# A change to a kernel

A Trainium2 kernel in raw Bass. Each change is traced through the code before it is run; then its result is given, and at the end why.

## The inputs

From the reference program:

~~~python
D_MODEL = 2048
BATCH = 1
SEQ = 128
DEPTH = 2
DEC_BATCH = 1
DEC_SEQ = 512
PAST_LEN = 128
GRID_W = 64
EPS = 1e-6
CHUNK = 64
Q_BLOCK = 128
H_A = 4
DK_A = 128
DV_A = 128
W_A = H_A * DV_A
CONV_K = 5
H_B = 8
Q_LORA = 512
KV_LORA = 256
NOPE_DIM = 128
ROPE_DIM = 64
AXIS_ROPE = ROPE_DIM // 2
DV_B = 128
W_B = H_B * DV_B
ROPE_THETA = 10000.0
SM_SCALE = (NOPE_DIM + ROPE_DIM) ** -0.5
H_C = 4
DK_C = 128
DV_C = 128
W_C = H_C * DV_C
MIX_W = W_A + W_B + W_C
SPLIT_SIZES = (H_A * DK_A, H_A * DK_A, W_A, W_A, 2 * H_A, 2 * H_A,
               Q_LORA, KV_LORA, ROPE_DIM, W_B,
               H_C * DK_C, H_C * DK_C, W_C, W_C, W_C, 2 * H_C, 2 * H_C)
N_IN = sum(SPLIT_SIZES)
kernel_name = 'hybrid_gdn_mla_mlstm_diffusion_step'
~~~

The reference program's inputs, by name, type and shape:

~~~text
x_prompt: float32 [1, 128, 2048]
x_sample: float32 [1, 512, 2048]
cache_mla_ckv: float32 [1, 2, 128, 256]
cache_mla_krope: float32 [1, 2, 128, 64]
state_gdn: float32 [1, 2, 2, 4, 128, 128]
state_mlstm_c: float32 [1, 2, 2, 4, 128, 128]
state_mlstm_n: float32 [1, 2, 2, 4, 128]
state_mlstm_m: float32 [1, 2, 2, 4]
c: float32 [1, 2048]
c_ctx: float32 [2048]
w_ada: float32 [2, 2048, 6144]
b_ada: float32 [2, 6144]
g_pre: float32 [2, 2048]
g_post: float32 [2, 2048]
w_in: float32 [2, 2048, 6496]
gdn_conv: float32 [2, 5, 1536]
gdn_a_log: float32 [2, 2, 4]
gdn_dt_bias: float32 [2, 2, 4]
gdn_norm: float32 [2, 128]
mla_q_norm: float32 [2, 512]
mla_kv_norm: float32 [2, 256]
mla_w_uq: float32 [2, 512, 1536]
mla_w_ukv: float32 [2, 256, 2048]
mlstm_b_i: float32 [2, 2, 4]
mlstm_b_f: float32 [2, 2, 4]
mlstm_norm: float32 [2, 128]
w_out: float32 [2, 2048, 2048]
~~~

## The kernel

This version passes the check below. Parts that the changes do not touch are left out, as marked.

~~~python
import itertools
import math
from contextlib import ExitStack
import numpy as np
import concourse.bass as bass
from concourse import mybir
F32 = mybir.dt.float32
F32R = mybir.dt.float32r
F16 = mybir.dt.float16
ACT = mybir.ActivationFunctionType
ALU = mybir.AluOpType
AX = mybir.AxisListType.X
P = 128
DEPTH, D_MODEL, CTX, LAT = 2, 2048, 128, 512
# ... lines 15 to 18 left out
KT = D_MODEL // P
# ... lines 20 to 22 left out
KEYS = TOK + PAST
# ... lines 24 to 28 left out
STATE_W = P + 2
# ... lines 30 to 35 left out
ADA_TILES = ADA_COLS // P
ADA_FIRST = (0, 2, 1, 3)
ADA_SLOTS = 4
ROW_GROUPS = 4
COND_W = P // ROW_GROUPS
# ... lines 41 to 50 stand in the diff
CELLS = 8
PIECE = 2
PARTS = 2 * CELLS // PIECE
# ... lines 54 to 68 stand in the diff
C_BLOCK_ID = C_BLOCK + ROW_GROUPS
C_WIDTH = C_BLOCK_ID + P // ROW_GROUPS
PRM = {}
_at = 0
for _n, _w in (("g_pre", 16), ("g_post", 16), ("conv", 12 * CONV_K), ("gdn_norm", 1),
               ("q_norm", 4), ("kv_norm", 2), ("mlstm_norm", 1), ("gates", 4)):
    PRM[_n] = _at
    _at += _w
PRM_WIDTH = _at
class Stage:
    def __init__(self, name, sems, passed, book):
        self.name, self.sems, self.passed = name, sems, passed
        self.book = book.setdefault(name, {e: {} for e in sems})
        self.total = {e: self.book[e].get("", 1) for e in sems}
    def body(self, me, eng, turn):
        return Body(self, me, eng, turn)
class Body:
    def __init__(self, stage, me, eng, turn):
        self.stage, self.me, self.eng, self.n = stage, me, eng, 0
        self.base = {e: 0 if turn is None else int(turn * stage.total[e]) for e in stage.sems}
        self.seen = {}
# ... lines 90 to 100 left out
    def wait(self, who, label):
        n = self.stage.book[who].get(label, 1)
        if self.seen.get(who, 0) < n:
            self.seen[who] = n
            self.eng.wait_ge(self.stage.sems[who], self.value(who, n))
    def note(self):
        self.stage.book[self.me][""] = self.n
    def leave(self):
        self.note()
        self.eng.sem_inc(self.stage.passed, 1)
    def end(self):
# ... lines 112 to 115 left out
        self.eng.sem_inc(self.stage.passed, 1)
def build(nc, io, book):
    ctx = ExitStack()
    with ctx:
        def sb(name, shape, dt=F32):
            return ctx.enter_context(nc.sbuf_tensor(name, shape, dt))
        def ps(name, shape):
            return ctx.enter_context(nc.psum_tensor(name, shape, F32))
        def sem(name):
            return ctx.enter_context(nc.semaphore(name))
        def stage(name, engines="pe act dve"):
            return Stage(name, {e: sem(f"{name}_{e}_steps") for e in engines.split()}, sem(f"{name}_passed"), book)
        h_hi = sb("h_hi", [P, KT, TOK], F32R)
# ... lines 129 to 136 stand in the diff
        W = sb("work", [P, 17, TOK])
        con = sb("constants", [P, C_WIDTH])
        lvl = sb("level_masks", [P, 2, LEVELS, P], F16)
        prm = sb("parameters", [P, PRM_WIDTH])
        cond = sb("cond", [P, KT, COND_W])
        mod = sb("mod", [P, 4 * KT, 2])
        mul = sb("mul", [P, KT, 2])
        cond_t = mul
        tokc = sb("token_columns", [P, 7, TILES, 8])
        colt = sb("column_temps", [P, 12, TILES])
        hcw = sb("head_conv", [P, 3, CONV_K])
        state = sb("state", [P, 2, 2 * STATE_W])
        mxs = sb("row_sums", [P, 4, TILES])
        mprev = sb("m_prev", [8, 2, TILES])
        m0 = sb("m0", [8, 1])
        mout = sb("m_out", [8, 2])
        cst = sb("small_constants", [P, 3])
        pj = [ps(f"projection{i}", [P, 2, 512]) for i in range(2)]
        wa = ps("wa", [P, 1024])
        wb = ps("wb", [P, 1024])
# ... lines 157 to 159 left out
        ones = con[:, C_ONE:C_ONE + P]
        select = con[:, C_SEL:C_SEL + 2]
# ... lines 162 to 214 left out
        convs = [flat(15, CONVW), flat(10, CONVW, xo), flat(7, CONVW)]
        def ada_slot(s):
            return flat_from(10, s * ADA_COLS, ADA_COLS)
# ... lines 218 to 225 stand in the diff
        def high_parts_at(n):
            l, m = divmod(n, STREAM_HALVES)
            return (l * len(HIGH_BY_ACT) + HIGH_BY_ACT.index(m)) * (CELLS // PIECE)
# ... lines 229 to 233 left out
        wa_halves, wb_halves = (x[:, :].rearrange("p (a n) -> p a n", a=2) for x in (wa, wb))
        work_flat = W[:, :, :].rearrange("p a n -> p (a n)")
        def part(at, n):
            return work_flat[:, at:at + n]
# ... lines 238 to 253 left out
        def latent_split(l):
            return l * STREAM_HALVES + STREAM["gates"] + STREAM["gdn"] + STREAM["mlstm"] + 31
        raw_full = [sem(f"raw_full{s}") for s in range(RAW_SLOTS)]
        raw_free = [sem(f"raw_free{s}") for s in range(RAW_SLOTS)]
        ada_full = [sem(f"ada_full{s}") for s in range(ADA_SLOTS)]
        ada_free = [sem(f"ada_free{s}") for s in range(ADA_SLOTS)]
# ... lines 260 to 265 stand in the diff
        split_done = sem("split_done")
        split_part = sem("split_part")
        split_used = sem("split_used")
        const_in = sem("const_in")
        x_in = sem("x_in")
        params_in = sem("params_in")
        x_ahead = sem("x_ahead")
        x_late = sem("x_late")
        rows_out = sem("rows_out")
        m0_in = sem("m0_in")
        m_out = sem("m_out_stored")
        rows_in = [sem(f"rows_in{d}") for d in range(2)]
        state_in = [sem(f"state_in{d}") for d in range(2)]
        state_out = [sem(f"state_out{d}") for d in range(2)]
        crows_in = [sem(f"mlstm_rows_in{d}") for d in range(2)]
        cstate_in = [sem(f"mlstm_state_in{d}") for d in range(2)]
        cstate_out = [sem(f"mlstm_state_out{d}") for d in range(2)]
        cache_in = sem("cache_in")
        latent_out = sem("latent_out")
        high_part = sem("high_part")
        y_out = sem("y_out")
# ... lines 287 to 289 left out
        s_norm = [stage(f"norm{l}", "pe act dve") for l in range(DEPTH)]
# ... lines 291 to 301 left out
        def _(sp):
            sp.dma_start(con[:, :], io["constants"]).then_inc(const_in, 16)
            sp.dma_start(lvl[:, :, :, :], io["levels"]).then_inc(const_in, 16)
            sp.dma_start(cond_t[:, :, :], io["cond"]).then_inc(const_in, 16)
            sp.dma_start(bada[:, :, :], io["b_ada"]).then_inc(const_in, 16)
            def stream(n):
                if n >= RAW_SLOTS:
                    sp.wait_ge(raw_free[n % RAW_SLOTS], n // RAW_SLOTS)
                sp.dma_start(raw[:, n % RAW_SLOTS, :, :].rearrange("p c n -> p (c n)"),
                             io["w_stream"][n // STREAM_HALVES, n % STREAM_HALVES, :, :]).then_inc(raw_full[n % RAW_SLOTS], 16)
            for i in range(len(ADA_FIRST)):
                for k in range(KT):
                    u = i * KT + k
                    if u >= ADA_SLOTS:
                        sp.wait_ge(ada_free[u % ADA_SLOTS], u // ADA_SLOTS)
                    sp.dma_start(ada_slot(u % ADA_SLOTS), io["w_ada"][i, k, :, :]).then_inc(ada_full[u % ADA_SLOTS], 16)
# ... lines 318 to 333 stand in the diff
        @block.gpsimd
        def _(pool):
            pool.wait_ge(const_in, 64)
            pool.sem_inc(split_used, 2)
            for l in range(0, DEPTH):
                if l == 0:
                    Q = s_sq[0].body("pool", pool, None)
                    Q.wait("act", "square1")
                    Q.link(nc.gpsimd.tensor_tensor(wt(8), wt(0), wt(1), ALU.add), "squares1")
                    for k in range(2, KT):
                        Q.wait("act", f"square{k}")
                        Q.link(nc.gpsimd.tensor_tensor(wt(8), wt(8), wt(k % 4), ALU.add), f"squares{k}")
                    Q.leave()
                for n in range(l * STREAM_HALVES, (l + 1) * STREAM_HALVES):
                    s = n % RAW_SLOTS
                    pool.wait_ge(split_used, n + 1)
                    pool.wait_ge(raw_full[s], (n // RAW_SLOTS + 1) * 16)
                    by_act = n - l * STREAM_HALVES in HIGH_BY_ACT
                    if by_act:
                        pool.sem_inc(split_part, CELLS // PIECE)
# ... lines 354 to 365 left out
                    pool.sem_inc(raw_free[s], 1)
                    pool.sem_inc(split_done, 1)
                B = s_res.body("pool", pool, l)
                B.wait("act", "rstd copied")
                pool.wait_ge(x_ahead, (l + 1) * X_AHEAD * 16)
                for k in POOL_TILES:
# ... lines 372 to 374 left out
                    B.did(nc.gpsimd.tensor_tensor(xo[:, k, :], xo[:, k, :], x_tile(k), ALU.add), f"added{k}")
                B.leave()
        @block.tensor
        def _(pe):
            mm = nc.tensor.matmul
            def parts_ready(n):
                pe.wait_ge(split_done, n + 1)
            def project(out, n, second=None):
                last = None
                for half in range(2):
                    parts_ready(n + half)
                    if half and second:
                        second()
                    for c in range(CELLS):
                        k = half * CELLS + c
                        tile = (k + CELLS) % KT if second else k
                        for a in range(2):
                            hs = slice(a * HALF, (a + 1) * HALF)
                            o = out[:, a, 0:HALF]
# ... lines 394 to 404 stand in the diff
            def used_and(B, last, n, label):
# ... lines 406 to 426 stand in the diff
                    self.B, self.n, self.tiles, self.at = B, n, tiles, 0
                def cells(self, count):
                    for _ in range(count):
                        j, k = divmod(self.at, KT)
# ... lines 431 to 434 left out
                        half, c = divmod(k, CELLS)
                        if c == 0:
                            parts_ready(self.n + (2 * j + half))
                        for a in range(2):
                            hs, o = slice(a * HALF, (a + 1) * HALF), pj[j % 2][:, a, 0:HALF]
                            mm(o, w_hi[:, half, c, :], h_hi[:, k, hs], start=(k == 0), stop=False)
                            mm(o, w_hi[:, half, c, :], h_lo[:, k, hs], start=False, stop=False)
                            last = mm(o, w_lo[:, half, c, :], h_hi[:, k, hs], start=False, stop=(k == KT - 1))
                        if c == CELLS - 1:
                            last.then_inc(split_used, 1)
                        self.at += 1
                def finish(self):
                    self.cells(self.tiles * KT - self.at)
            def each_tile(out, lhs, rhs):
                last = None
                for t in range(TILES):
                    last = mm(T(out, t), T(lhs, t), T(rhs, t), start=True, stop=True)
# ... lines 452 to 472 left out
            for l in range(0, DEPTH):
# ... lines 474 to 485 left out
                def turned(i):
                    A.wait("dve", f"rows{i}")
                    for c in range(ADA_TILES):
                        at = (i * ADA_TILES + c) * 2
                        last = mm(pj[0][:, 0, at:at + 2], ada_rows[:, c * P:(c + 1) * P], select, start=True, stop=True)
                    A.did(last, f"turned{i}")
                def gate_cells(ks):
                    for k in ks:
                        half, c = divmod(k, CELLS)
# ... lines 495 to 508 left out
                if l == 0:
# ... lines 510 to 518 left out
                    Q.wait("act", "rstd")
                    Q.leave()
                gate_cells(range(KT // 2))
                if l == 0:
# ... lines 523 to 528 left out
                    pe.sem_inc(wide_room, 1)
# ... lines 530 to 548 left out
                for h in range(0, H_A):
# ... lines 550 to 562 left out
                    B.wait("act", "q rstd")
# ... lines 564 to 647 left out
                for h in range(0, H_C):
# ... lines 649 to 661 left out
                    for n in range(TILES):
                        for d in range(2):
                            out, t = (wa, wb)[d], walk(d)[n]
                            if n:
                                B.wait("dve", f"h taken{d}{n - 1}")
                            last = mm(out[:, 512:512 + VAL_W], T(M_S[d], t), values[:, t, 0:VAL_W], start=True, stop=(n == 0))
                            if n == 0:
                                B.did(last, f"numden{d}0")
                            else:
# ... lines 671 to 674 left out
                                B.did(mm(out[:, 512:512 + VAL_W], T(M_Q[d], t), cell_state(1, d), start=False, stop=True),
# ... lines 676 to 678 left out
                            B.did(mm(out[:, 0:VAL_W], T(M_K[d], t), values[:, t, 0:VAL_W], start=True, stop=True), f"kv{d}{n}")
# ... lines 680 to 684 left out
                    B.wait("act", "h scaled")
                    B.did(transposed(wa, wt(4)), "h turned")
                    B.wait("act", "ahead taken4")
# ... lines 688 to 707 stand in the diff
                M = B
                B = s_mla.body("pe", pe, l)
                n0_ = int(l * STREAM_HALVES + (STREAM["gates"] + STREAM["gdn"] + STREAM["mlstm"] + STREAM["mla_in"]))
# ... lines 711 to 713 left out
                def three(out, hi, lo, xh, xl, first, last):
                    mm(out, hi, xh, start=first, stop=False)
                    mm(out, hi, xl, start=False, stop=False)
                    return mm(out, lo, xh, start=False, stop=last)
                def some_values(g, tiles):
                    n = n0_ + value_half(g)
                    parts_ready(n)
                    for t in tiles:
                        for k in range(KV_TILES):
                            at = k * KEYS + t * P
                            cs = slice(k * HEADS_OF_VALUES, (k + 1) * HEADS_OF_VALUES)
                            wh, wl = (w[:, n % 2, cs, :].rearrange("p c n -> p (c n)") for w in (w_hi, w_lo))
                            last = three(value_bank(t), kvh[:, at:at + P], kvl[:, at:at + P], wh, wl,
# ... lines 727 to 731 left out
                def key_product(h, out):
                    n = n0_ + key_half(h)
                    parts_ready(n)
                    for k in range(KV_TILES):
                        for a in range(2):
                            at = k * KEYS + a * (KEYS // 2)
# ... lines 738 to 781 left out
                def output(i):
# ... lines 783 to 788 left out
                    for j in range(nk):
                        last = mm(wa[:, 768:768 + P], values4[:, k0 + j, vs], T(probs_t[i % 2], j),
                                  start=(j == 0), stop=(j == nk - 1))
                    B.did(last, f"o{i}")
                def next_head(i):
# ... lines 794 to 805 left out
                    if m == 2:
                        B.wait("act", f"q nope taken{h}")
                        query_product(h, 1, wb_halves, range(0, 2))
# ... lines 809 to 815 stand in the diff
                M.wait("act", "key pe taken")
                some_values(0, VALUE_TILES[4:6])
                M.wait("act", "taken14")
                key_product(0, pj[0])
                M.wait("dve", "cq split")
# ... lines 821 to 851 left out
                for f in range(0, KT // 2):
                    B = s_out.body("pe", pe, l * (KT // 2) + f)
                    n0_ = int(l * STREAM_HALVES + f * 4 + (STREAM_HALVES - STREAM["out"]))
                    project(pj[0], n0_, rest_split).then_inc(split_used, 1)
                    B.wait("dve", "begun")
                    project(pj[1], n0_ + 2, rest_split).then_inc(split_used, 1)
# ... lines 858 to 865 stand in the diff
                B.leave()
                if l == 0:
                    Q = s_sq[1].body("pe", pe, None)
                    for k in range(KT):
                        Q.wait("act", f"square{k}")
                        for a in range(2):
                            last = mm(pj[1][:, a, 0:HALF], ones, x_tile(k)[:, a * HALF:(a + 1) * HALF],
# ... lines 873 to 876 left out
        def _(act):
# ... lines 878 to 887 left out
            def high_parts(n):
                s = n % RAW_SLOTS
                act.wait_ge(raw_full[s], (n // RAW_SLOTS + 1) * 16)
# ... lines 891 to 903 left out
            for l in range(0, DEPTH):
# ... lines 905 to 939 left out
                def gate(at):
# ... lines 941 to 1051 left out
                for h in range(0, H_C):
                    B = s_mls.body("act", act, l * H_C + h)
                    n0_ = int(l * STREAM_HALVES + h * 10 + (STREAM["gates"] + STREAM["gdn"] + 10))
                    for d in range(2):
                        at = d * STATE_W
                        act.dma_start(state[:, 1, at:at + P], io["state_c"][l, d, h, :, :]).then_inc(cstate_in[d], 16)
                        act.dma_start(state[:, 1, at + P:at + VAL_W], io["state_n"][l, d, h, :, :]).then_inc(cstate_in[d], 16)
# ... lines 1059 to 1074 left out
                    for d in range(2):
                        at = d * STATE_W
                        B.wait("dve", f"state{d}0")
                        act.dma_start(io["new_c"][l, d, h, :, :], state[:, 0, at:at + P]).then_inc(cstate_out[d], 16)
                        act.dma_start(io["new_n"][l, d, h, :, :], state[:, 0, at + P:at + VAL_W]).then_inc(cstate_out[d], 16)
# ... lines 1080 to 1086 left out
                    rsqrt(B, mxs[:, 2, :], mxs[:, 0, :], mxs[:, 1, :], 1.0 / P, "h rstd")
# ... lines 1088 to 1103 left out
                for k in range(2):
                    squared(k, xt(4 + k), f"cq squared{k}")
                for j in range(5):
                    B.did(A(wt(j), xt(4 + j), ACT.Copy), f"taken{j}")
                for k in range(2, Q_TILES):
                    B.wait("dve", "cq added")
                    squared(k, xt(4 + k), f"cq squared{k}")
                n0_ = int(l * STREAM_HALVES + (STREAM["gates"] + STREAM["gdn"] + STREAM["mlstm"]))
# ... lines 1112 to 1117 stand in the diff
                        act.wait_ge(split_used, latent_split(l))
                        for k in range(KV_TILES):
                            at = k * KEYS
                            B.did(A(h_hi[:, 4:7, :].rearrange("p a n -> p (a n)")[:, at:at + TOK], wt(4 + k), ACT.Copy),
# ... lines 1122 to 1134 left out
                    if j == 5:
                        B.wait("dve", "cq squares")
                        for k in range(KV_TILES):
                            squared(k, wt(4 + k), f"ckv squared{k}")
                    if j == 6:
                        act.dma_start(io["new_kr"][l, :, :], W[0:64, 6, 0:CTX]).then_inc(latent_out, 16)
                        B.wait("pe", "cq sum")
                        B.wait("dve", "ckv squares")
                        rsqrt(B, wt(14), wa[:, 0:TOK], wt(14), 1.0 / (Q_TILES * P), "cq rstd")
                    if j == 8:
                        B.wait("pe", "ckv sum")
# ... lines 1146 to 1211 left out
                B.did(A(wa[:, 0:TOK], wt(4), ACT.Exp, scale=-0.5), "rstd")
                B.link(A(wt(5), wt(4), ACT.Exp, scale=-0.5), "rstd copied")
# ... lines 1214 to 1225 left out
                if l == 0:
                    Q.wait("pe", "sum")
                    Q.link(A(halves(wt(5)), pj[1][:, :, 0:HALF], ACT.Ln, bias=cst[:, 0:1], scale=1.0 / D_MODEL))
                    Q.did(A(wa[:, 0:TOK], wt(5), ACT.Exp, scale=-0.5), "rstd")
# ... lines 1230 to 1233 left out
        def _(dve):
            V = nc.vector
            tt, ts, stt = V.tensor_tensor, V.tensor_scalar, V.scalar_tensor_tensor
# ... lines 1237 to 1255 stand in the diff
            B.did(V.memset(cond[:, :, :], 0.0), "eps")
            dve.wait_ge(const_in, 64)
            B.wait("act", "cond exp")
            sigmoid_from_exp(B, cond[:, :, 0:2])
            B.link(tt(cond[:, :, 0:2], cond[:, :, 0:2], cond_t[:, :, :], ALU.mult))
            B.end()
            for l in range(0, DEPTH):
                dve.wait_ge(params_in, (l + 1) * 16)
                dve.sem_inc(s_init.passed, 1)
# ... lines 1265 to 1268 left out
                def ada_group(i):
                    for s in range(ADA_SLOTS):
                        dve.wait_ge(ada_free[s], (i + 1) * (KT // ADA_SLOTS))
                    A.did(V.tensor_copy(ada_rows, (wa, wb)[i % 2][:, :]), f"rows{i}")
                    A.wait("pe", f"turned{i}")
                    at = ADA_FIRST[i] * ADA_TILES
                    A.link(tt(mod[:, at:at + ADA_TILES, :],
                              pj[0][:, 0, i * 2 * ADA_TILES:(i + 1) * 2 * ADA_TILES].rearrange("p (a b) -> p a b", b=2),
                              bada[:, 0, at:at + ADA_TILES].unsqueeze(2).to_broadcast([P, ADA_TILES, 2]), ALU.add))
                def mul_part(part):
                    ks = slice(part * KT // 2, (part + 1) * KT // 2)
                    N.link(stt(mul[:, ks, :], mod[:, KT + ks.start:KT + ks.stop, :], 1.0,
# ... lines 1281 to 1288 left out
                if l == 0:
                    ada_group(0)
                    Q.wait("act", "rstd")
# ... lines 1292 to 1301 left out
                else:
                    dve.wait_ge(wide_added, GATE_UNITS + NORM_UNITS)
# ... lines 1304 to 1306 left out
                    Q.wait("act", "rstd")
# ... lines 1308 to 1362 left out
                for h in range(0, H_A):
# ... lines 1364 to 1389 left out
                    B.wait("act", "k rstd")
                    B.did(tt(wt(1), wt(1), wt(12), ALU.mult), "k normed")
                    silu(2, wt(4))
                    B.wait("act", "q rstd")
# ... lines 1394 to 1488 left out
                    B.wait("act", "o rstd")
# ... lines 1490 to 1492 left out
                for h in range(0, H_C):
# ... lines 1494 to 1521 left out
                    for n in range(TILES):
                        for d in range(2):
# ... lines 1524 to 1529 left out
                            else:
# ... lines 1531 to 1535 left out
                                B.did(stt(cell_state(1, d), cell_state(1, d), MROWS[d][1][:, e:e + 1], out[:, 0:VAL_W],
                                          ALU.mult, ALU.add), f"state{d}{n}")
                            em = tokc[:, 5 + d, t, h + 4 * d:h + 4 * d + 1]
                            B.link(stt(r, den, -1.0, em, ALU.mult, ALU.max))
                            B.link(tt(r, r, den, ALU.max))
                            B.link(V.reciprocal(r, r))
                            if t in done:
                                B.link(stt(T(wt(12), t), out[:, 512:512 + P], r, T(wt(12), t), ALU.mult, ALU.add),
                                       f"h taken{d}{n}")
                            else:
                                B.link(ts(T(wt(12), t), out[:, 512:512 + P], r, None, ALU.mult), f"h taken{d}{n}")
                            done.add(t)
# ... lines 1548 to 1550 left out
                    B.did(stt(xo[:, h + (H_A + H_B), :], wa[:, 0:TOK], par("mlstm_norm", 1), wt(14), ALU.mult, ALU.mult))
                    B.end()
                B = s_min.body("dve", dve, l)
                kvh = h_hi[:, 4:7, :].rearrange("p a n -> p (a n)")
                kvl = h_lo[:, 4:7, :].rearrange("p a n -> p (a n)")
                B.wait("act", "cq squared1")
                B.link(tt(wt(8), wt(14), wt(16), ALU.add), "cq added")
# ... lines 1558 to 1577 stand in the diff
                            B.did(stt(wt(k), wt(k), par("q_norm", 4)[:, k:k + 1], wt(14), ALU.mult, ALU.mult))
                    if j == 9:
                        B.wait("act", "ckv rstd")
                        for k in range(KV_TILES):
# ... lines 1582 to 1587 stand in the diff
                    s = slice(k * KEYS + TOK, (k + 1) * KEYS)
                    c = flat(15, 2 * P)[:, k * P:(k + 1) * P]
                    B.link(V.tensor_copy(kvh[:, s], c))
# ... lines 1591 to 1595 left out
                for k in range(Q_TILES):
                    B.wait("act", f"latent hi{k}")
                    B.did(tt(h_lo[:, k, :], wt(k), h_hi[:, k, :].bitcast(F32), ALU.subtract), "cq split")
                B.wait("dve", "cq split")
# ... lines 1600 to 1602 left out
                n0_ = int(l * STREAM_HALVES + (STREAM["gates"] + STREAM["gdn"] + STREAM["mlstm"] + STREAM["mla_in"]))
# ... lines 1604 to 1627 left out
                for g in range(H_B // HEADS_OF_VALUES):
                    first, end = g * PASSES, (g + 1) * PASSES
                    for i in range(first, end):
# ... lines 1631 to 1634 left out
                        B.link(ts(mxs[:, 1, t:t + 1], mxs[:, 0, t:t + 1], -SM_SCALE, None, ALU.mult), f"max{i}")
# ... lines 1636 to 1640 left out
                        B.link(ts(p, p, mxs[:, 3, t:t + 1], None, ALU.mult), f"normed{i}")
# ... lines 1642 to 1652 left out
                dve.wait_ge(wide_added, GATE_UNITS if l == 0 else len(UNITS))
                B.link(tt(mul[:, :, :], mod[:, (2 + l) * KT:(3 + l) * KT, :],
                          par("g_post", KT).unsqueeze(2).to_broadcast([P, KT, 2]), ALU.mult))
                for k in range(H_B):
                    B.wait("act", f"hi{k}")
                    B.did(tt(h_lo[:, k, :], xo[:, H_A + k, :], h_hi[:, k, :].bitcast(F32), ALU.subtract))
                B.end()
# ... lines 1660 to 1667 stand in the diff
                        for a, b, n, at in ((0, CTX, 0, 0), (CTX, HALF, 0, 1), (HALF, TOK, 1, 1)):
# ... lines 1669 to 1679 stand in the diff
                B.wait("act", "rstd")
                dve.wait_ge(x_ahead, (l + 1) * X_AHEAD * 16)
                own = [k for k in range(KT) if k not in POOL_TILES]
                part = (MLA_SCORES[0][:, 0:TOK], wb[:, 0:TOK])
                for i in range(0, len(own), 2):
                    for j, k in enumerate(own[i:i + 2]):
# ... lines 1686 to 1688 left out
                    for j, k in enumerate(own[i:i + 2]):
# ... lines 1690 to 1692 left out
                        B.did(tt(xo[:, k, :], part[j], x_tile(k), ALU.add), f"added{k}")
                B.end()
def column_tiles(w, picks):
    depth, rows_, _ = w.shape
    w = np.concatenate([w, np.zeros((depth, rows_, 1), w.dtype)], axis=2)
    w = w[:, :, np.concatenate(picks)]
    w = w.reshape(depth, rows_ // (CELLS * P), CELLS, P, len(picks), P)
    return w.transpose(0, 4, 1, 3, 2, 5).reshape(depth, -1, P, CELLS * P)
def small_cells(w, picks):
    depth, rows_, _ = w.shape
    w = w[:, :, np.concatenate(picks)].reshape(depth, rows_ // P, P, len(picks), P)
    w = w.transpose(0, 2, 1, 3, 4).reshape(depth, P, -1)
    fill = np.zeros(w.shape[:2] + (CELLS * P - w.shape[2],), w.dtype)
    return np.concatenate([w, fill], axis=2)
def swapped(first):
    at = np.arange(64)
    return np.concatenate([first + at, first + (at // 32) * 32 + (at % 32 + 16) % 32])
def constants():
# ... lines 1711 to 1718 left out
    at = np.arange(LAT)
# ... lines 1720 to 1737 left out
def kernel(x_prompt, x_sample, cache_mla_ckv, cache_mla_krope, state_gdn, state_mlstm_c,
# ... lines 1739 to 1747 left out
    at = np.cumsum([0, 512, 512, 512, 512, 8, 8, 512, 256, 64, 1024, 512, 512, 512, 512, 512, 8, 8])
    qa, ka, va, za, ga, ba, cq, ckv, kr, zb, qc, kc, vc, oc, zc, ic, fc = at[:17]
# ... lines 1750 to 1762 left out
    for h in range(H_B):
        keys = small_cells(mla_w_ukv, [h * 256 + np.arange(P)])
        queries = small_cells(mla_w_uq, [h * 192 + np.arange(P), swapped(h * 192 + P)])
        heads.append([keys, queries])
# ... lines 1767 to 1770 left out
    rows_ = np.concatenate([tile(0, n) for n in list(range(4)) + list(range(12, 16)) + list(range(4, 12))])
    stream = np.concatenate([column_tiles(w_in, picks), heads,
# ... lines 1773 to 1778 left out
    put("conv", gdn_conv.reshape(L, CONV_K, 12, P).transpose(0, 3, 2, 1).reshape(L, P, 12 * CONV_K))
# ... lines 1780 to 1783 left out
    put("gates", np.stack([a.reshape(L, 8) for a in (gdn_a_log, gdn_dt_bias, mlstm_b_i, mlstm_b_f)], axis=2))
    arrays = {
        "constants": con, "levels": lvl, "params": params,
        "x": features_first(np.concatenate([x_prompt[0], x_sample[0]], axis=0)),
# ... lines 1788 to 1795 stand in the diff
        "cache_ckv": cache_mla_ckv[0].transpose(0, 2, 1).reshape(L, 2, P, PAST).transpose(0, 2, 1, 3).reshape(L, P, 2 * PAST),
        "cache_kr": cache_mla_krope[0].transpose(0, 2, 1),
    }
    arrays = {n: np.ascontiguousarray(a) for n, a in arrays.items()}
# ... lines 1800 to 1803 left out
    for _ in range(2):
        nc = bacc.Bacc("TRN2", target_bir_lowering=False, num_devices=1, dynamic_dma_scratch_size=1024)
        io = {n: nc.dram_tensor(f"in_{n}", a.shape, F16 if n == "levels" else F32, kind="ExternalInput").ap()
              for n, a in arrays.items()}
        io.update({n: nc.dram_tensor(f"out_{n}", s, F32, kind="ExternalOutput").ap() for n, s in outs.items()})
        build(nc, io, book)
    r = run_bass_kernel_spmd(nc, [{f"in_{n}": a for n, a in arrays.items()}], core_ids=[0])
    got = {n: r.results[0][f"out_{n}"] for n in outs}
    y = got["y"].transpose(2, 1, 0).reshape(TOK, D_MODEL)
    return (y[None, :CTX], y[None, CTX:],
            got["new_ckv"].transpose(0, 3, 2, 1).reshape(1, L, CTX, 2 * P),
            got["new_kr"].transpose(0, 2, 1)[None],
            got["new_gdn"][None], got["new_c"][None], got["new_n"][None, ..., 0], got["new_m"][None, ..., 0])
~~~

## The check

Each version is built for the chip and then run in the instruction-level simulator with its race detector on. The run must end, and the outputs must be finite and agree with the reference within bounds. A version can fail by a data race, a semaphore race, a deadlock, NaN or inf, wrong values, a read of memory that it has not written, or a refusal by the build. The simulator fills memory that was never written with NaN and refuses most reads of bytes that still belong to an earlier tile. The race detector takes semaphore waits and drains, with what follows from them, as order. Queue order serves between TensorE's matmuls and transposes, except in the row-tile case below; on another engine it does not order a compute instruction's write after an earlier compute instruction's read, whatever the distance. It also counts as data races, when nothing orders them, two engines on one PSUM bank and 32-partition quadrant, reads included; two matmuls from different row tiles of one tiling mode into one bank and quadrant; and two Pool instructions in which different Q7 cores both read or both write the same 16 partitions, the cores being counted from each operand's start partition. A wait on an engine's compute instruction covers its earlier compute instructions. Most reads of SBUF or PSUM bytes last written under another tensor's name are refused, padding included.

## Change 1, to the kernel above

~~~diff
--- before.py
+++ after.py
@@ -41,10 +41,11 @@
 BLOCK = P // ROW_GROUPS
 BLOCKS_W = 640 // ROW_GROUPS
 QUADS = KT // ROW_GROUPS
-WIDE_SLOTS = 2
+WIDE_SLOTS = 4
 WIDE = 512
 WIDE_CELLS = WIDE // P
-WIDE_CELL = 3
+WIDE_KS = 2
+TURN_CELL = 3
 HEADS_OF_VALUES = 4
 STREAM = dict(gates=2, gdn=8 * H_A, mlstm=10 * H_C, mla_in=30, mla=2 * H_B + H_B // HEADS_OF_VALUES, out=2 * KT)
 STREAM_HALVES = sum(STREAM.values())
@@ -54,15 +55,38 @@
 RAW_SLOTS = 2
 MLA_IN_AT = STREAM["gates"] + STREAM["gdn"] + STREAM["mlstm"]
 OUT_AT = STREAM_HALVES - STREAM["out"]
-def wide_plan():
-    gate = [(0, 8 + c, MLA_IN_AT + 10 + QUADS * c) for c in range(4)]
-    shift_and_scale = [(1, c, OUT_AT + QUADS * c) for c in range(8)]
-    last_gate = [(1, 8 + c, STREAM_HALVES + MLA_IN_AT + 10 + QUADS * c) for c in range(4)]
+def wide_units():
+    gate = [(0, 8 + c) for c in range(4)]
+    shift_and_scale = [(1, c) for c in range(8)]
+    last_gate = [(1, 8 + c) for c in range(4)]
     return gate + shift_and_scale + last_gate
-UNITS = wide_plan()
+UNITS = wide_units()
 GATE_UNITS = 4
 NORM_UNITS = 8
-BURST_AT = {at + q: (u, q) for u, (_, _, at) in enumerate(UNITS) for q in range(QUADS)}
+MIN_UNITS = 5
+MIN_RIDE = ({5: 10, 6: 10, 7: 10, 8: 10, 9: 10, 10: 10, 11: 10, 12: 10},
+            {5: 10, 6: 10, 7: 10, 8: 10, 9: 10, 10: 10, 11: 4})
+OUT_RIDE = 8
+OUT_RIDES = 2 * (NORM_UNITS + GATE_UNITS - MIN_UNITS)
+def ride_plan():
+    rides = []
+    for layer in range(DEPTH):
+        at = layer * STREAM_HALVES
+        rides += [(at + MLA_IN_AT + 2 * j + (2 if j >= 7 else 0), count) for j, count in MIN_RIDE[layer].items()]
+        if layer == 0:
+            rides += [(at + OUT_AT + 2 * p + 2, OUT_RIDE) for p in range(OUT_RIDES)]
+    return [at + (piece + 1) // 6 for at, count in rides for piece in range(count)]
+RIDE_AT = ride_plan()
+FETCH_BEHIND = {}
+for _i in range(len(UNITS) * KT // WIDE_KS):
+    _n = RIDE_AT[(_i - WIDE_SLOTS + 1) * WIDE_KS - 1] + 2 if _i >= WIDE_SLOTS else RIDE_AT[0] - 4
+    FETCH_BEHIND.setdefault(_n, []).append(_i)
+TURN_AT = {}
+for _l, _first in ((0, 0), (1, GATE_UNITS + NORM_UNITS)):
+    for _u, _j in enumerate((7, 10, 11, 13)):
+        TURN_AT[_l * STREAM_HALVES + MLA_IN_AT + 2 * _j] = _first + _u
+for _u in range(OUT_RIDES // 2 + 1):
+    TURN_AT[OUT_AT + (2 * (2 * _u + 1) if _u else 0)] = GATE_UNITS + _u
 C_ID, C_ONE, C_NEG, C_FOLD, C_ROPE = 0, 128, 256, 512, 640
 C_SEL = C_ROPE + TOK
 C_BLOCK = C_SEL + 2
@@ -129,8 +153,8 @@
         h_lo = sb("h_lo", [P, KT, TOK], F32R)
         xo = sb("xo", [P, KT, TOK])
         raw = sb("raw", [P, RAW_SLOTS, CELLS, P])
-        wide = sb("wide", [P, WIDE_SLOTS, ROW_GROUPS, WIDE])
-        wide_rows = sb("wide_rows", [P, WIDE])
+        wide = sb("wide", [P, WIDE_SLOTS, WIDE_KS, WIDE])
+        wide_rows = sb("wide_rows", [P, 2, WIDE])
         bada = sb("b_ada", [P, DEPTH, 48])
         w_hi = sb("w_hi", [P, 2, CELLS, P], F32R)
         w_lo = sb("w_lo", [P, 2, CELLS, P], F32R)
@@ -218,8 +242,9 @@
         def flat_from(i, at, n):
             return W[:, i:17, :].rearrange("p a n -> p (a n)")[:, at:at + n]
         ada_rows = wide[:, 0, 0:2, :].rearrange("p g n -> p (g n)")
-        def wide_bank(u):
-            return wb[:, (u % 2) * 512:(u % 2) * 512 + WIDE]
+        wide_sum = [wb[:, j * WIDE:(j + 1) * WIDE] for j in range(2)]
+        def wide_columns(u):
+            return wa[:, 1008 + (u % 2) * 2 * WIDE_CELLS:1008 + (u % 2 + 1) * 2 * WIDE_CELLS]
         X_TILES = [2, 3, 6, 7, 9, 10, 11, 12, 13, 14, 15, 16, 0, 1, 8, 4]
         X_AHEAD = 12
         HIGH_BY_ACT = (STREAM["gates"] + 2, STREAM["gates"] + 3)
@@ -260,6 +285,7 @@
         wide_full = [sem(f"wide_full{s}") for s in range(WIDE_SLOTS)]
         wide_free = [sem(f"wide_free{s}") for s in range(WIDE_SLOTS)]
         wide_room = sem("wide_room")
+        wide_step = sem("wide_step")
         wide_copied = sem("wide_copied")
         wide_turned = sem("wide_turned")
         wide_added = sem("wide_added")
@@ -318,16 +344,12 @@
                 if i == 1:
                     for n in range(RAW_SLOTS):
                         stream(n)
-            starts = sorted(BURST_AT)
-            behind = {}
-            for i in range(len(starts)):
-                behind.setdefault(starts[i - WIDE_SLOTS] + RAW_SLOTS if i >= WIDE_SLOTS else 8, []).append(i)
             for n in range(RAW_SLOTS, DEPTH * STREAM_HALVES):
                 stream(n)
-                for i in behind.get(n, ()):
-                    if i < WIDE_SLOTS:
+                for i in FETCH_BEHIND.get(n, ()):
+                    if i == 0:
                         sp.wait_ge(wide_room, 1)
-                    else:
+                    if i >= WIDE_SLOTS:
                         sp.wait_ge(wide_free[i % WIDE_SLOTS], i // WIDE_SLOTS)
                     sp.dma_start(wide[:, i % WIDE_SLOTS, :, :].rearrange("p c n -> p (c n)"),
                                  io["w_wide"][i, :, :]).then_inc(wide_full[i % WIDE_SLOTS], 16)
@@ -394,11 +416,8 @@
                             mm(o, w_hi[:, half, c, :], h_hi[:, tile, hs], start=(k == 0), stop=False)
                             mm(o, w_hi[:, half, c, :], h_lo[:, tile, hs], start=False, stop=False)
                             last = mm(o, w_lo[:, half, c, :], h_hi[:, tile, hs], start=False, stop=(k == KT - 1))
-                        if c == WIDE_CELL:
-                            if (n + half - 1) in BURST_AT and BURST_AT[n + half - 1][1] == QUADS - 1:
-                                wide_turn(BURST_AT[n + half - 1][0])
-                            if n + half in BURST_AT:
-                                wide_burst(*BURST_AT[n + half])
+                        if c == TURN_CELL and n + half in TURN_AT:
+                            wide_turn(TURN_AT[n + half])
                     if half == 0:
                         last.then_inc(split_used, 1)
                 return last
@@ -406,21 +425,14 @@
                 last.then_inc(split_used, 1)
                 pe.wait_ge(split_used, n + 2)
                 B.did(pe.nop(), label)
-            def wide_burst(u, quad):
-                i = u * QUADS + quad
-                s = i % WIDE_SLOTS
-                if quad == 0 and u >= 2:
+            def wide_turn(u):
+                pe.wait_ge(wide_copied, 2 * (u + 1))
+                if u >= 2:
                     pe.wait_ge(wide_added, u - 1)
-                pe.wait_ge(wide_full[s], (i // WIDE_SLOTS + 1) * 16)
-                for g in range(ROW_GROUPS):
-                    last = mm(wide_bank(u)[g * COND_W:(g + 1) * COND_W, :], cond[:, quad * ROW_GROUPS + g, :],
-                              wide[:, s, g, :], start=(quad == 0), stop=(quad == QUADS - 1))
-                last.then_inc(wide_free[s], 1)
-            def wide_turn(u):
-                pe.wait_ge(wide_copied, u + 1)
                 for c in range(WIDE_CELLS):
-                    last = mm(wide_bank(u)[:, 2 * c:2 * c + 2], wide_rows[:, c * P:(c + 1) * P], select,
-                              start=True, stop=True)
+                    for j in range(2):
+                        last = mm(wide_columns(u)[:, 2 * c + j:2 * c + j + 1], wide_rows[:, j, c * P:(c + 1) * P],
+                                  ones[:, 0:1], start=True, stop=True)
                 last.then_inc(wide_turned, 1)
             class Ahead:
                 def __init__(self, B, n, tiles):
@@ -688,20 +700,25 @@
                     B.leave()
                 B = s_min.body("pe", pe, l)
                 n0_ = int(l * STREAM_HALVES + (STREAM["gates"] + STREAM["gdn"] + STREAM["mlstm"]))
+                first_unit = 0 if l == 0 else GATE_UNITS + NORM_UNITS
                 for j in range(5, 15):
                     if j >= 7:
                         B.wait("act", f"taken{j - 2}")
+                    if j == 7:
+                        B.wait("act", "cq rstd")
+                    if j == 10:
+                        B.wait("act", "ckv rstd")
                     project(pj[j % 2], n0_ + 2 * j).then_inc(split_used, 1)
                     if j == 5:
                         B.wait("dve", "cq squares")
                         B.did(column_sums(wa, wt(8)), "cq sum")
                     if j == 7:
                         B.wait("dve", "ckv squares")
-                        B.wait("act", "cq rstd")
+                        pe.wait_ge(wide_added, first_unit + 1)
                         B.did(column_sums(wa, wt(7)), "ckv sum")
                     if j == 12:
-                        B.wait("act", "ckv rstd")
                         B.wait("dve", "roped")
+                        pe.wait_ge(wide_added, first_unit + 3)
                         mm(wa[:, 0:512], con[:, C_FOLD:C_FOLD + P], W[:, 7, 0:512], start=True, stop=True)
                         B.did(mm(wa[:, 512:TOK], con[:, C_FOLD:C_FOLD + P], W[:, 7, 512:TOK], start=True, stop=True),
                               "key pe")
@@ -809,7 +826,7 @@
                     if m == 3:
                         query_product(h, 1, wb_halves, range(2, Q_TILES))
                 M.wait("dve", "kv split")
-                pe.wait_ge(wide_added, GATE_UNITS if l == 0 else len(UNITS))
+                pe.wait_ge(wide_copied, 2 * (MIN_UNITS if l == 0 else len(UNITS)))
                 some_values(0, VALUE_TILES[0:2])
                 M.wait("act", "taken13")
                 some_values(0, VALUE_TILES[2:4])
@@ -858,8 +875,6 @@
                     B.did(pe.nop())
                     B.wait("dve", "taken0")
                     B.leave()
-                if l == 0:
-                    wide_turn(GATE_UNITS + NORM_UNITS - 1)
                 B = s_res.body("pe", pe, l)
                 B.wait("dve", "y squared")
                 B.did(halved_sums(pj[0], wt(8)), "sum")
@@ -1112,6 +1127,7 @@
                 for j in range(5, 15):
                     if j == 14:
                         B.wait("pe", "key pe")
+                        act.wait_ge(wide_added, GATE_UNITS if l == 0 else len(UNITS))
                         B.link(A(kp[:, 0:TOK], wa[:, 0:TOK], ACT.Copy), "key pe taken")
                         B.wait("dve", "ckv normed")
                         act.dma_start(io["new_ckv"][l, :, :, :], W[:, 4:6, 0:CTX]).then_inc(latent_out, 16)
@@ -1237,19 +1253,45 @@
             def sigmoid_from_exp(B, ap, label=None):
                 B.link(ts(ap, ap, 1.0, None, ALU.add))
                 B.link(V.reciprocal(ap, ap), label)
-            def copy_wide(u):
-                for s in range(WIDE_SLOTS):
-                    dve.wait_ge(wide_free[s], (u + 1) * QUADS // WIDE_SLOTS)
-                V.tensor_copy(wide_rows[:, :], wide_bank(u)).then_inc(wide_copied, 1)
             def add_wide(u):
-                layer, c, _ = UNITS[u]
+                layer, c = UNITS[u]
                 at = c * WIDE_CELLS
                 to = at + (KT if layer and at >= 2 * KT else 0)
                 dve.wait_ge(wide_turned, u + 1)
                 V.tensor_tensor(mod[:, to:to + WIDE_CELLS, :],
-                                wide_bank(u)[:, 0:2 * WIDE_CELLS].rearrange("p (a b) -> p a b", b=2),
+                                wide_columns(u).rearrange("p (a b) -> p a b", b=2),
                                 bada[:, layer, at:at + WIDE_CELLS].unsqueeze(2).to_broadcast([P, WIDE_CELLS, 2]),
                                 ALU.add).then_inc(wide_added, 1)
+            class Rider:
+                def __init__(self):
+                    self.at = 0
+                def pieces(self, count):
+                    for _ in range(count):
+                        u, k = divmod(self.at, KT)
+                        i, c = divmod(self.at, WIDE_KS)
+                        s = i % WIDE_SLOTS
+                        if c == 0:
+                            dve.wait_ge(wide_full[s], (i // WIDE_SLOTS + 1) * 16)
+                        if k == 0 and u:
+                            dve.wait_ge(wide_copied, 2 * u)
+                        for j in range(2):
+                            if k == 0:
+                                ts(wide_sum[j], wide[:, s, c, :], cond[:, k, j:j + 1], None,
+                                   ALU.mult).then_inc(wide_step, 1)
+                            else:
+                                dve.wait_ge(wide_step, 2 * self.at + j - 1)
+                                stt(wide_sum[j], wide[:, s, c, :], cond[:, k, j:j + 1], wide_sum[j],
+                                    ALU.mult, ALU.add).then_inc(wide_step, 1)
+                        self.at += 1
+                        if c == WIDE_KS - 1:
+                            dve.wait_ge(wide_step, 2 * self.at)
+                            dve.sem_inc(wide_free[s], 1)
+                        if k == KT - 1:
+                            if u not in (0, 1, GATE_UNITS + NORM_UNITS, GATE_UNITS + NORM_UNITS + 1):
+                                add_wide(u - 1)
+                            for j in range(2):
+                                V.tensor_copy(wide_rows[:, j, :], wide_sum[j]).then_inc(wide_copied, 1)
+            rider = Rider()
             B = s_init.body("dve", dve, None)
             B.did(V.memset(cst[:, 0:1], EPS))
             B.did(V.memset(cst[:, 1:2], math.log(DK_SCALE)))
@@ -1558,20 +1600,19 @@
                 for k in range(2, Q_TILES):
                     B.wait("act", f"cq squared{k}")
                     B.link(tt(wt(8), wt(8), wt(14 + 2 * (k % 2)), ALU.add), "cq squares")
+                rider.pieces(MIN_RIDE[l][5])
                 B.wait("act", "ckv squared1")
                 B.link(tt(wt(7), wt(14), wt(16), ALU.add), "ckv squares")
+                rider.pieces(MIN_RIDE[l][6])
+                add_wide(0 if l == 0 else GATE_UNITS + NORM_UNITS)
                 def zb(j):
                     e, x = wt(10 + 2 * (j % 2)), wt(11 + 2 * (j % 2))
                     B.wait("act", f"zb sigmoid{j}")
                     B.did(tt(xo[:, H_A + j - 7, :], x, e, ALU.mult), f"zb{j}")
-                first_unit = 0 if l == 0 else GATE_UNITS + NORM_UNITS
-                unit_behind = {7: first_unit, 8: first_unit + 1, 10: first_unit + 2, 12: first_unit + 3}
                 for j in range(7, 14):
-                    if j in unit_behind:
-                        copy_wide(unit_behind[j])
                     zb(j)
-                    if j in unit_behind:
-                        add_wide(unit_behind[j])
+                    if l and j == 12:
+                        add_wide(len(UNITS) - 1)
                     if j == 7:
                         B.wait("act", "cq rstd")
                         for k in range(Q_TILES):
@@ -1582,6 +1623,7 @@
                             B.link(stt(wt(4 + k), wt(4 + k), par("kv_norm", 2)[:, k:k + 1], wt(16), ALU.mult, ALU.mult),
                                    "ckv normed")
                         B.link(tt(wt(7), wt(6), con[:, C_ROPE:C_ROPE + TOK], ALU.mult), "roped")
+                    rider.pieces(MIN_RIDE[l].get(j, 0))
                 dve.wait_ge(split_used, latent_split(l))
                 dve.wait_ge(cache_in, (l + 1) * 48)
                 for k in range(KV_TILES):
@@ -1660,8 +1702,8 @@
                 for f in range(0, KT // 2):
                     B = s_out.body("dve", dve, l * (KT // 2) + f)
                     B.did(V.memset(cst[:, 2:3], 0.0), "begun")
-                    if l == 0 and f:
-                        copy_wide(GATE_UNITS + f - 1)
+                    if l == 0 and f and 2 * f - 1 < OUT_RIDES:
+                        rider.pieces(OUT_RIDE)
                     for j in range(2):
                         B.wait("act", f"square{j}")
                         k = 2 * f + j
@@ -1669,11 +1711,10 @@
                             B.did(ts(xo[:, k, a:b], pj[j][:, n, a - n * HALF:b - n * HALF], mul[:, k, at:at + 1], None,
                                      ALU.mult), f"taken{j}")
                         B.link(tt(wt(8), wt(8), wt(j), ALU.add))
-                        if l == 0 and f and j == 0:
-                            add_wide(GATE_UNITS + f - 1)
+                        if l == 0 and j == 0 and 2 * f < OUT_RIDES:
+                            rider.pieces(OUT_RIDE)
                     B.end()
                 if l == 0:
-                    copy_wide(GATE_UNITS + NORM_UNITS - 1)
                     add_wide(GATE_UNITS + NORM_UNITS - 1)
                 B = s_res.body("dve", dve, l)
                 B.did(V.memset(cst[:, 2:3], 0.0), "y squared")
@@ -1788,8 +1829,8 @@
         "cond": np.stack([c_ctx.reshape(KT, P).T, c[0].reshape(KT, P).T], axis=2),
         "b_ada": cols(b_ada, 48).transpose(1, 0, 2),
         "w_ada": np.stack([w_ada[0].reshape(KT, P, -1)[:, :, g * ADA_COLS:(g + 1) * ADA_COLS] for g in ADA_FIRST]),
-        "w_wide": np.concatenate([w_ada[layer].reshape(QUADS, ROW_GROUPS, P, -1)[..., c * WIDE:(c + 1) * WIDE]
-                                  .transpose(0, 2, 1, 3).reshape(QUADS, P, ROW_GROUPS * WIDE) for layer, c, _ in UNITS]),
+        "w_wide": np.concatenate([w_ada[layer].reshape(KT // WIDE_KS, WIDE_KS, P, -1)[..., c * WIDE:(c + 1) * WIDE]
+                                  .transpose(0, 2, 1, 3).reshape(KT // WIDE_KS, P, WIDE_KS * WIDE) for layer, c in UNITS]),
         "w_stream": stream,
         "state_gdn": state_gdn[0], "state_c": state_mlstm_c[0], "state_n": state_mlstm_n[0][..., None],
         "m0": state_mlstm_m[0].reshape(L, 8, 1),
~~~

### Trace

1. The diff, hunk by hunk.
 - Constants: `WIDE_SLOTS` becomes 4, `WIDE_KS=2` and `TURN_CELL=3` appear.
 - Plan tables: `UNITS` loses its position; `RIDE_AT`, `FETCH_BEHIND` and `TURN_AT` are new.
 - Buffers: `wide` is [P,4,2,512], `wide_rows` is [P,2,512].
 - Views: `wide_sum` is both banks of `wb`; `wide_columns` is `wa` columns 1008:1024.
 - Semaphore `wide_step` is new. SP fetches follow `FETCH_BEHIND`.
 - PE: bursts are gone; `wide_turn` is keyed by `TURN_AT`. `s_min` moves the rstd waits and adds `wide_added` waits. The values wait moves to `wide_copied`. The final turn leaves the end of the out stage.
 - ACT: one `wide_added` wait before the key-pe read.
 - DVE: `Rider` is new, and its rides and adds stand in `s_min` and `s_out`.
 - Host: `w_wide` is repacked.

2. Counts. STREAM is 2+32+40+30+18+32 = 154, so `MLA_IN_AT`=74 and `OUT_AT`=122. `OUT_RIDES`=14. Pieces: 80 + 14·8=112 + 64 = 256 = 16 units × 16. Units 0-4 run in min of layer 0, 5-11 in out, 12-15 in layer 1. The DVE out rides are j==0 for f=0..6 (7) and the start of f=1..7 (7), which gives 14. `TURN_AT`: 88, 94, 96, 100 for units 0-3; 122 for 4; 128, 132, ..., 152 for 5-11; 242, 248, 250, 254 for 12-15. All keys are even, so they match half 0 of a `project`. The last fetch, i=127, indexes `RIDE_AT[247]`, which is in range.

3. Space. Per partition: h_hi, h_lo and xo 122880; raw 8192; wide 16384; wide_rows 4096; bada 384; w_hi and w_lo 16384; W 43520; constants 1318·4=5272; prm 416; cond 2048; mod 512; mul 128; tokc 1120; colt 240; hcw 60; state 2080; mxs 80; the four small ones 64. That is 223860, plus lvl at 512 bytes per level. With 7 levels it is 227444, about 227584 when padded. 224 KiB less the 1024 scratch is 228352. It fits up to 8 levels; `LEVELS` is in left-out lines. PSUM is unchanged at 8 banks.

4. Is the arithmetic right? Each piece adds `wide[:, s, c, :] * cond[:, k, j]`, k=2i+c within a unit. The host array is (8, P, 2·512), matching i and c. `wide_turn` multiplies `wide_rows[:, j, c*P:(c+1)*P]` by `ones[:, 0:1]`, a sum over 128 partitions, into column 2c+j. `add_wide` reads it with b=2. The values agree. The DVE instructions take one SBUF tensor, one [P,1] scalar and at most one PSUM tensor; the outputs are fp32. Legal.

5. Rider ordering on DVE. At piece `at`, j, the wait is `2*self.at + j - 1`. The former write of `wide_sum[j]` was increment 2(at-1)+j+1, the same number. At k=0, `wait_ge(wide_copied, 2*u)` covers the reads by the copies. Before the copies, `wait_ge(wide_step, 2*self.at)` covers the last sums, since c=1 at k=15. `wide_free` rises only after that wait.

6. Can `wide_rows` be overwritten while PE reads it? Unit 1's copies (piece 31, j=8) follow `add_wide(0)`, which waits `wide_turned` 1. Unit 2 adds unit 1 first, unit 3 adds 2, unit 4 adds 3, unit 5 adds 4. Unit 12 follows `add_wide(11)`, unit 13 follows `add_wide(12)`. Every overwrite follows its turn.

7. Does a turn meet a DVE read of `wa` bank 1? Turn 2 waits only `wide_added` 1, but also `wide_copied` 6, and those copies stand behind `add_wide(1)`. Turn 1 waits 4 copies, behind `add_wide(0)`. The later ones are alike, so the pair in the bank is ordered.

8. `wa` bank 1 against the other users in min. Turn 0 at n=88 follows PE's wait on "cq rstd", which ends ACT's read. `column_sums(wa, wt(7))` follows `wide_added` 1. Turn 1 at n=94 follows "ckv rstd". The key-pe matmuls follow `wide_added` 3. Turn 3 at n=100 lies between key pe and ACT's read; ACT waits `wide_added` 4 and so follows both turn and add. In layer 1 the numbers are 13, 15 and 16, equally met.

9. Deadlock in min? DVE's piece 47 (j=9) runs `add_wide(1)`, needing n=94 on PE; PE there needs "taken8" and "ckv rstd", both before DVE's wait. Piece 79 (j=12) needs n=100, project(13); PE needs "roped" (j=9), `wide_added` 3 (unit 2 added at piece 63, j=11) and taken11. Layer 1 adds unit 15 at j=12 after zb(12), needing n=254, the same place. ACT's wait at j=14 comes later. No cycle.

10. Can SP's wait hold back a needed stream? Fetch 4 sits behind n=86 and waits for pieces 0-1, which need only tiles up to 83. Pieces 48-49 are held until n=94 is turned; their refill fetch sits behind 95+2=97, after 94 was sent. In the out stage, ride p needs streams up to 123+2p, and its refills sit behind 126+2p or later. SP does not block its own release.

11. `wb` ownership. DVE's first sum follows "cq squared3", which follows ACT's taken4, and so PE's tile 4 and the mLSTM work. PE takes `wb` for values after `wide_copied` 10, exactly unit 4's second copy; layer 1 waits 32. In out, the first ride follows square0. In `s_res`, DVE's `wb` temporary follows `wide_turned` 12, which followed `wide_copied` 24.

12. The out stage's `wa` bank 1. Turn 4 at n=122 writes 1008:1016 in half 0 of the first project, before `rest_split` runs. The last MLA output also stands in bank 1, `wa[:, 768:768 + P]`. Has its reader finished? The waits of turn 4 (`wide_copied` 10, `wide_added` 3) were met in min and prove nothing. PE's waits between the last `output(i)` and the loop are in left-out lines 821-851; if only `rest_split` waits for the heads, this is a bank conflict. Printed lines neither show nor exclude it.

13. Later turns: turn 5 (n=128) waits for 12 copies, behind add 4. Turn 11 (n=152) is added before DVE's memset "y squared", PE's sum waits for that, and ACT's write of `wa` follows the sum. Ordered.

14. `ada_rows` is slot 0 of `wide`, the same 1024 columns; fetch 0 waits `wide_room`, and the other slots are not aliased. The consumers of `mod` wait 4, 12 and 16 adds, and each count is reached.

15. Weighing. Counts, sums, slots and cross-engine waits close. The riskiest new access is turn 4 in `wa` bank 1 at n=122, beside the last head's output; no printed line closes it, so a data race stays as the main alternative. Among the printed accesses the tightest is turn 3 beside key pe, closed by `act.wait_ge(wide_added, GATE_UNITS if l == 0 else len(UNITS))`. The forecast is a pass, with moderate confidence.

Verdict before the run: it passes the check (chance of passing: 62 in 100).

### Result

The version failed with a data race.

~~~text
PsumBankConflict: PSUM bank conflict (core 0): PE WRITE(wa) and the earlier DVE READ(wa) both use PSUM bank 5, partitions 0-31, and nothing orders them: the earlier instruction is DVE instruction #1349 and engine PE is only synchronized with DVE instructions through #1348.
Prior Instruction I-34246 : DVE TensorTensor wait:S[mla_pe_steps]>=138 out=[dt.float32@xo_set+7040:[[10240, 128], [1, 128]]] in=[dt.float32@xo_set+7040:[[10240, 128], [1, 128]], dt.float32@wa_set+768:[[1024, 128], [1, 128]]] op=AluOpType.mult  update:S[mla_dve_steps]++1
Current Instruction I-15797 :  PE Matmult wait:S[wide_added]>=3 out=[dt.float32@wa_set+1008:[[1024, 128], [1, 1]]] in=[dt.float32@constants_set+128:[[1318, 128], [1, 1]], dt.float32@wide_rows_set:[[1024, 128], [1, 128]]] start_tensor_calc=True stop_tensor_calc=True tile_size=(128, 128) tile_position=(0, 0) 
~~~

## Trying a fix

Step 12 found this. PE's Matmult into `wa_set+1008`, waiting `S[wide_added]>=3`, is turn 4, and DVE #1349, reading `wa_set+768`, is the last head's product; both touch bank 5. PE is ordered only through #1348. The turn must follow `rest_split`, which runs at half 1, tile 123.

~~~diff
--- before.py
+++ after.py
@@ -87,5 +87,5 @@
         TURN_AT[_l * STREAM_HALVES + MLA_IN_AT + 2 * _j] = _first + _u
 for _u in range(OUT_RIDES // 2 + 1):
-    TURN_AT[OUT_AT + (2 * (2 * _u + 1) if _u else 0)] = GATE_UNITS + _u
+    TURN_AT[OUT_AT + (2 * (2 * _u + 1) if _u else 1)] = GATE_UNITS + _u
 C_ID, C_ONE, C_NEG, C_FOLD, C_ROPE = 0, 128, 256, 512, 640
 C_SEL = C_ROPE + TOK
~~~

Turn 4 now follows half 1's first four cells, which read `h_lo` tiles 0-3. DVE writes those after the product, so PE's wait for them, likely in `rest_split`, covers #1349. `add_wide(4)` comes only in the ride at the start of f=1, after this project, so no cycle arises. Turn 5 still waits for 12 copies. No count or space changes. The main risk is a later fault that this one hid, perhaps in a left-out use of `wa` or `wb`. Chance of passing: 80 in 100.

The patched version passed the check.

The run confirms that half 1 orders the turn behind the last head's read; it was a simulator run, not a chip. The patch cures the fault: it adds no wait, and the turn follows `rest_split()`. It gives up only the turn's place in half 0. The waits in `rest_split` are left out, and the forecast calls that part likely. The try says that the turn must follow `rest_split`; that is stricter than the rule, since a wait of its own for the product, placed before turn 4 in half 0, would also have ordered it.

## Why change 1 failed

The rule is in the check and on the Trainium skill's PSUM page: two engines on one bank and 32-partition quadrant need order, even at disjoint columns. Before the change the turns wrote to `wb`, and no printed line of half 0 of the first out `project` wrote to `wa`.

The page measures the `PSUM_COLLISION` error for TensorE writes that overlap VectorE reads in one bank and quadrant, disjoint columns included, and says that colliding reads mostly get wrong data. On a chip the fault therefore shows only if the two accesses overlap in time.

The trace in hindsight. Step 12 found the place and the victim's bank, and showed that turn 4's two waits "prove nothing", but then ended with "Printed lines neither show nor exclude it", and step 15 forecast a pass.

The printed code leaned clearly towards the fault. `tile = (k + CELLS) % KT if second else k` makes half 0 use tiles 8 to 15. On the host, `list(range(4)) + list(range(12, 16)) + list(range(4, 12))` gives that half the other branches' rows and leaves the MLA heads to half 1. With `second()` called only before half 1, the design lets half 0 start without waiting for the heads. A new write there to the bank of `wa[:, 768:768 + P]` therefore needed order of its own, and had none.

The patched version supplies that order by place alone. Half 1 reads `h_lo` tiles 0 to 7, which DVE writes after the last head's product, so the wait that those reads need covers the product too.

The assumption left unchecked was that an earlier PE wait might cover the last output's read.

To carry over. When a PSUM write moves to a bank that another stage uses, find the wait that covers the last read or write of that bank and quadrant by each other engine before it; in a projection whose second half alone carries the waits for that stage, a write placed in the first half has no such cover.
